# A change to a kernel

A Trainium2 kernel in Tile for eight cores. Each change is traced through the code before it is run; then its result is given, and at the end why.

## The inputs

From the reference program:

~~~python
D_MODEL = 1024
BATCH = 1
SEQ = 2048
DEPTH = 1
CONV_CH = D_MODEL // 4
CONV_GROUPS = 4
CONV_WIDTH = 31
RET_VDIM = 64
RET_KDIM = RET_VDIM // 2
RET_HEADS = (3 * D_MODEL // 8) // RET_VDIM
RET_CHUNK = 128
ATT_HDIM = 64
ATT_HEADS = (3 * D_MODEL // 8) // ATT_HDIM
DILATED_BRANCHES = ((128, 1), (512, 4), (2048, 16))
ATT_BLOCK = 128
N_BUCKETS = 32
MAX_DISTANCE = 2048
D_FF = 4 * D_MODEL
EPS = 1e-6
ROPE_BASE = 10000.0
NEG_INF = -1e30
RET_W = RET_HEADS * RET_VDIM
ATT_W = ATT_HEADS * ATT_HDIM
MIX_W = CONV_CH + RET_W + ATT_W
IN_SIZES = (2 * CONV_CH, RET_HEADS * RET_KDIM, RET_HEADS * RET_KDIM, RET_W, RET_W, ATT_W, ATT_W, ATT_W)
IN_W = sum(IN_SIZES)
IN_SPLITS = [sum(IN_SIZES[:i + 1]) for i in range(len(IN_SIZES) - 1)]
kernel_name = "hybrid_conv_retention_dilated_attn"
F32 = jnp.float32
_drawn_inputs = setup_float32
def setup_float32(seed: int = 0) -> dict:
    key = jax.random.key(0)
    ks = jax.random.split(key, 15)
    nrm = lambda k, shape: jax.random.normal(k, shape, F32)
    return {
        "x": nrm(ks[0], (BATCH, SEQ, D_MODEL)),
        "norm1_g": 1.0 + 0.02 * nrm(ks[1], (DEPTH, D_MODEL)),
        "w_in": nrm(ks[2], (DEPTH, D_MODEL, IN_W)) * D_MODEL ** -0.5,
        "conv_w": nrm(ks[3], (DEPTH, CONV_WIDTH, CONV_CH)) * CONV_WIDTH ** -0.5,
        "conv_b": 0.02 * nrm(ks[4], (DEPTH, CONV_CH)),
        "conv_g": 1.0 + 0.02 * nrm(ks[5], (DEPTH, CONV_CH)),
        "ret_g": 1.0 + 0.02 * nrm(ks[6], (DEPTH, RET_W)),
        "q_g": 1.0 + 0.02 * nrm(ks[7], (DEPTH, ATT_HDIM)),
        "k_g": 1.0 + 0.02 * nrm(ks[8], (DEPTH, ATT_HDIM)),
        "w_out": nrm(ks[9], (DEPTH, MIX_W, D_MODEL)) * MIX_W ** -0.5,
        "norm2_g": 1.0 + 0.02 * nrm(ks[10], (DEPTH, D_MODEL)),
        "w_ff1": nrm(ks[11], (DEPTH, D_MODEL, D_FF)) * D_MODEL ** -0.5,
        "w_ff2": nrm(ks[12], (DEPTH, D_FF, D_MODEL)) * D_FF ** -0.5,
        "rel_bias": 0.1 * nrm(ks[13], (N_BUCKETS, ATT_HEADS)),
    }
def setup_float32(seed=0):
    import zlib
    import numpy as np
    out = dict(_drawn_inputs(seed))
    spreads = {}
    factors = {'norm1_g': 3.174,
     'conv_b': 19.315,
     'conv_g': 60.84,
     'ret_g': 7.328,
     'q_g': 8.0,
     'k_g': 8.0,
     'norm2_g': 10.65,
     'rel_bias': 23.417}
    for name, (base, spread) in spreads.items():
        noise = np.random.default_rng([zlib.crc32(name.encode()), seed]).standard_normal(out[name].shape)
        drawn = base * np.exp(spread * noise) if base else spread * noise
        out[name] = __import__('jax').numpy.asarray(drawn.astype(out[name].dtype))
    for name, factor in factors.items():
        out[name] = (out[name] * factor).astype(out[name].dtype)
    return out
def setup_inputs():
    return {k: jnp.asarray(v).astype(jnp.bfloat16) for k, v in setup_float32(0).items()}
~~~

## The kernel

This version passes the check below. Parts that the changes do not touch are left out, as marked.

~~~python
import math
import ml_dtypes
import numpy as np
import concourse.bass as bass
from concourse import mybir
BF = mybir.dt.bfloat16
F32 = mybir.dt.float32
AF = mybir.ActivationFunctionType
ALU = mybir.AluOpType
AX = mybir.AxisListType
SEQ, D = 2048, 1024
NEG = -1.0e30
EPS = 1e-6
GROUPS = [list(range(8))]
C_CONV, C_RQ, C_RK, C_RV, C_RG, C_AQ, C_AK, C_AV = 0, 512, 704, 896, 1280, 1664, 2048, 2432
TA, TB, TCP, TD, TE, TN = 0, 384, 896, 1088, 1280, 1536
def input_shard_spec():
    return {}
def _bucket(dist):
    dist = np.asarray(dist)
    nf = np.maximum(dist, 1).astype(np.float32)
    large = 16 + (np.log(nf / np.float32(16)) / np.float32(math.log(2048 / 16)) * np.float32(16)).astype(np.int32)
    large = np.minimum(large, 31)
    return np.where(dist < 16, dist, large)
def _tables():
# ... lines 26 to 41 left out
        for s_ in range(2):
# ... lines 43 to 52 left out
    def put(c, base, dist, dil, ok):
        ok = ok & (dist >= 0) & (dist <= 128)
        b = _bucket(np.clip(dist, 0, 128) * dil)
        for n in range(len(dist)):
            if ok[n]:
                oh[c, b[n], base + n] = 1.0
            else:
                oh[c, 32, base + n] = NEG
# ... lines 61 to 72 left out
    ident = np.eye(128).astype(ml_dtypes.bfloat16)
    mats = np.concatenate([bo, ident], axis=1)
    return cst, dec, oh, mats
def kernel(tc, ins, outs):
    nc = tc.nc
    PE, V, A, G, SP = nc.tensor, nc.vector, nc.scalar, nc.gpsimd, nc.sync
# ... lines 79 to 83 left out
    NCST = cst_np.shape[2]
# ... lines 85 to 92 left out
    with tc.manual_schedule(engines={mybir.EngineType.SP, mybir.EngineType.Pool, mybir.EngineType.PE}), es:
        pp = es.enter_context(tc.sbuf_pool(name="persist", bufs=1))
        ps = es.enter_context(tc.psum_pool(name="ps", bufs=1))
        dr = es.enter_context(tc.tile_pool(name="dr", bufs=1, space=bass.MemoryType.DRAM))
        def mm_ps(shape=None, dt=F32):
            return ps.tile(shape or [128, 512], dt, tag="mm", bufs=2, name="mm")
        def cv_ps():
            return ps.tile([128, 512], F32, tag="cv", bufs=1, name="cv")
        def s_ps():
            return ps.tile([128, 1024], F32, tag="S", bufs=2, name="S")
        def tp_ps(shape):
            return ps.tile(shape, BF, tag="tp", bufs=1, name="tp")
        pid = SP.partition_id()
        vid = V.partition_id()
        A.add_instruction(mybir.InstLoadActFuncSet(act_func_set_id=6, name=nc.get_next_instruction_name(), engine=mybir.EngineType.Activation))
        xsp = pp.tile([128, 2, D], BF, name="xsp")
        wo = pp.tile([128, 8, D], BF, name="wo")
        mixT = pp.tile([128, 8, 256], BF, name="mixT")
        mats = pp.tile([128, 256], BF, name="mats_t")
        bones, ident = mats[:, 0:128], mats[:, 128:256]
        gall = pp.tile([128, 128], F32, name="gall")
        one = pp.tile([128, 1], F32, name="one")
        gal2 = pp.tile([128, 16], F32, name="gal2")
        epst = pp.tile([128, 1], F32, name="epst")
        st_ss = pp.tile([128, 8], F32, name="st_ss")
        st_ln = pp.tile([128, 8], F32, name="st_ln")
        st_r = pp.tile([128, 8], F32, name="st_r")
        junk = pp.tile([128, 512], BF, name="junk")
        junk2 = pp.tile([128, D], BF, name="junk2")
        ep = tc.tile_pool(name="early", bufs=1)
        ea = ep.__enter__()
        wp = tc.tile_pool(name="win", bufs=1, side="right")
        e = wp.__enter__()
        xs = e.tile([128, 2, D], BF, name="xs")
        xh = e.tile([32, D], BF, name="xh")
        cst = e.tile([128, NCST], F32, name="cst_t")
        oh = e.tile([33, TN], BF, tag="oh", name="oh_t")
        vecs = e.tile([128, 128], BF, name="vecs")
        vecs2 = e.tile([32, 128], BF, name="vecs2")
        relx = e.tile([33, 6], BF, name="relx")
# ... lines 133 to 137 left out
        wk = e.tile([128, 8, 384], BF, tag="wA", name="wk")
        wv = e.tile([128, 8, 384], BF, tag="wB", name="wv")
        wr = e.tile([128, 8, 768], BF, name="wr")
        wq = e.tile([128, 8, 384], BF, name="wq")
        wcv = e.tile([128, 8, 512], BF, name="wcv")
        decT = e.tile([128, 6, 128], BF, name="decT")
        def rows(dst, r0, n, ap):
            G.dma_start(out=dst[r0:r0 + n, :], in_=ap.rearrange("o (r f) -> (o r) f", f=128))
        for t in range(2):
            SP.dma_start(out=xs[:, t, :], in_=x_d[bass.ds(pid * 256 + 128 * t, 128), :])
        SP.dma_start(out=xh[:], in_=x_d[bass.ds(((pid + 7) % 8) * 256 + 224, 32), :])
        SP.dma_start(out=cst[:], in_=cst_d[bass.ds(pid, 1), :, :].rearrange("o p c -> (o p) c"))
        SP.dma_start(out=wk[:], in_=w_in[:, :, C_AK:C_AK + 384])
# ... lines 151 to 157 left out
        for r, n in ((8, "q_g"), (9, "k_g")):
            G.dma_start(out=vecs[r:r + 1, :].rearrange("o (two f) -> o two f", two=2), in_=ins[n][:, :].unsqueeze(1).to_broadcast([1, 2, 64]))
        G.dma_start(out=relx[0:32, :], in_=ins["rel_bias"][:, :])
        G.dma_start(out=vecs[32:94, :], in_=ins["conv_w"][0].rearrange("t (r f) -> (t r) f", f=128))
# ... lines 162 to 165 left out
        T = ea.tile([128, 1280, 6], BF, name="T")
        bdA = e.tile([128, 2, 4, 64], BF, name="bdA")
        bdB = e.tile([64, 2, 2, 64], BF, name="bdB")
# ... lines 169 to 171 left out
        def rstd(ss, ln, r):
            n = ss.shape[0]
            A.activation(ln, ss, AF.Ln, bias=epst[0:n, :])
            A.activation(r, ln, AF.Exp, scale=-0.5)
        def bc(ap, n):
            return ap.unsqueeze(2).to_broadcast([ap.shape[0], ap.shape[1], n])
        def sig(src, n, tag):
            ex = e.tile([128, 512], F32, tag="sig", bufs=3, name="sig")[:, 0:n]
            V.tensor_scalar(ex, src, -43.0, None, op0=ALU.max)
            A.activation(ex, ex, AF.Exp, scale=-1.0)
            A.activation(ex, ex, AF.Ln, bias=one[:])
            A.activation(ex, ex, AF.Exp, scale=-1.0)
            return ex
        V.memset(junk[:], 0.0)
        warm = mm_ps()
        for n in range(18):
            PE.matmul(warm[:], lhsT=junk[:, 0:128], rhs=junk[:, 0:512], start=True, stop=True)
        h, hh = xs, xh
        hT = e.tile([128, 8, 288], BF, name="hT")
        A.activation(junk2[:], xs[:, 0, :], AF.Square, scale=1.0 / 32, accum_out=st_ss[:, 0:1])
        rstd(st_ss[:, 0:1], st_ln[:, 0:1], st_r[:, 0:1])
        A.activation(junk2[:], xs[:, 1, :], AF.Square, scale=1.0 / 32, accum_out=st_ss[:, 1:2])
        rstd(st_ss[:, 1:2], st_ln[:, 1:2], st_r[:, 1:2])
        V.tensor_scalar(h[:, 0, :], xs[:, 0, :], st_r[:, 0:1], None, op0=ALU.mult)
        A.activation(junk2[0:32, :], xh[:], AF.Square, scale=1.0 / 32, accum_out=st_ss[0:32, 2:3])
        rstd(st_ss[0:32, 2:3], st_ln[0:32, 2:3], st_r[0:32, 2:3])
        V.tensor_scalar(h[:, 1, :], xs[:, 1, :], st_r[:, 1:2], None, op0=ALU.mult)
        V.tensor_scalar(hh[:], xh[:], st_r[0:32, 2:3], cst[0:32, 0:1], op0=ALU.mult, op1=ALU.mult)
        gtp = tp_ps([128, 128])
        PE.transpose(gtp[:], vecs[:], ident)
        V.tensor_copy(gall[:], gtp[:])
        kg8 = e.tile([128, 1], F32, name="kg8")
        V.tensor_scalar(kg8[:], gall[:, 8:9], 0.125, None, op0=ALU.mult)
        for k2 in range(4):
            tp = (tp_ps if k2 % 2 else lambda sh: mm_ps(sh, BF))([128, 2, 288])
            for k in range(2):
                kk = 2 * k2 + k
                for t in range(2):
                    PE.transpose(tp[:, k, 32 + 128 * t:160 + 128 * t], h[:, t, 128 * kk:128 * kk + 128], ident)
                PE.transpose(tp[:, k, 0:32], hh[:, 128 * kk:128 * kk + 128], ident[0:32, 0:32])
            V.tensor_scalar(hT[:, 2 * k2, :], tp[:, 0, :], gall[:, 2 * k2:2 * k2 + 1], None, op0=ALU.mult)
            A.activation(hT[:, 2 * k2 + 1, :], tp[:, 1, :], AF.Copy, scale=gall[:, 2 * k2 + 1:2 * k2 + 2])
        hTh = [hT[:, k, 32:288] for k in range(8)]
        hTp = [hT[:, k, 32:288].rearrange("p (j a r) -> p r a j", j=16, a=4) for k in range(8)]
        bt = mm_ps()
        for n in range(12):
            PE.matmul(bt[:, 6 * n:6 * n + 6], lhsT=oh[:, 128 * n:128 * n + 128], rhs=relx[:], start=True, stop=True)
        bts = e.tile([128, 12, 6], BF, name="bts")
        V.tensor_copy(bts[:].rearrange("p n h -> p (n h)"), bt[:, 0:72])
        kvall = e.tile([128, 8, 128], BF, name="kvall")
        kall = ea.tile([128, 8, 768], BF, name="kall")
        vall = dr.tile([SEQ, 384], BF, name="vall")
        dgs = []
        def diag(cb):
            dg = e.tile([128, 31, 128], BF, tag=("dg", "wB")[cb], name="dg")
            wrow = gall[:, 32:94].rearrange("p (t r) -> p t r", r=2)[:, :, cb]
            G.affine_select(dg[:], bc(wrow, 128), pattern=[[0, 31], [-1, 128]], compare_op=ALU.is_equal, fill=0.0, base=0, channel_multiplier=1)
            dgs.append(dg)
        diag(0)
        ccx = tc.collective(replica_groups=GROUPS, shared_outs=[kall[:], vall[:], kvall[:]], sems=3)
        cc = ccx.__enter__()
        def qk_proj(w):
            pq = s_ps()
            for b in range(3):
                for k in range(8):
                    PE.matmul(pq[:, 256 * b:256 * b + 256], lhsT=w[:, k, 128 * b:128 * b + 128], rhs=hTp[k], start=k == 0, stop=k == 7)
            sq = e.tile([128, 768], BF, tag="sq", bufs=1, name="sq")
            A.activation(sq[:, 0:512], pq[:, 0:512], AF.Square)
            A.activation(sq[:, 512:768], pq[:, 512:768], AF.Square)
            return pq, sq
        def qk_norm(st, dst, g, rev):
            pq, sq = st
            res = None
            for c0, n in ((0, 512), (512, 256)):
                pm = mm_ps()
                PE.matmul(pm[:, 0:n], lhsT=bones, rhs=sq[:, c0:c0 + n], start=True, stop=True)
                ln = e.tile([128, 512], F32, tag="sig", bufs=3, name="qln")
# ... lines 249 to 254 left out
        hc = e.tile([128, 2, 288], BF, name="hc")
        def glu_mm(cb):
            pg = s_ps()
            for half in (1, 0):
                for k in range(8):
                    PE.matmul(pg[:, 512 * half:512 * half + 288], lhsT=wcv[:, k, 256 * half + 128 * cb:256 * half + 128 * cb + 128], rhs=hT[:, k, :], start=k == 0, stop=k == 7)
            ex = sig(pg[:, 512:800], 288, "c")
            V.tensor_tensor(hc[:, cb, :], pg[:, 0:288], ex, op=ALU.mult)
        conv_st, conv_q = {}, []
        def conv_gen():
            for cb in range(2):
# ... lines 266 to 270 left out
                cv = e.tile([128, 256], F32, tag="cvb", bufs=2, name="cvb")
                A.activation(cv[:], pc[:, 0:256], AF.Identity, bias=gal2[:, 8 + cb:9 + cb])
                sq = e.tile([128, 256], BF, tag="csq", bufs=2, name="csq")
# ... lines 274 to 276 left out
        conv_it = conv_gen()
        def conv(n):
            for _ in range(n):
                next(conv_it, None)
        def conv_norm(cb):
            cv, sq = conv_st[cb]
            pm = mm_ps()
            PE.matmul(pm[:, 0:256], lhsT=bones, rhs=sq[:], start=True, stop=True)
            ln = e.tile([128, 512], F32, tag="sig", bufs=3, name="qln")[:, 0:256]
            A.activation(ln, pm[:, 0:256], AF.Ln, bias=epst[:])
            A.activation(ln, ln, AF.Exp, scale=-0.5)
            V.scalar_tensor_tensor(cv[:], in0=cv[:], scalar=gal2[:, 10 + cb:11 + cb], in1=ln, op0=ALU.mult, op1=ALU.mult)
            ex = sig(cv[:], 256, "c2")
            G.tensor_tensor(mixT[:, cb, :].rearrange("p (r n) -> p n r", r=4), cv[:].rearrange("p (n r) -> p n r", r=4), ex.rearrange("p (n r) -> p n r", r=4), op=ALU.mult)
        def tm(w, c0, n, t):
            pq = mm_ps()
            for k in range(8):
                PE.matmul(pq[:, 0:n], lhsT=hTh[k][:, 128 * t:128 * t + 128], rhs=w[:, k, c0:c0 + n], start=k == 0, stop=k == 7)
            return pq
        kT = ea.tile([128, 3, 256], BF, name="kT")
        qT = ea.tile([128, 3, 256], BF, name="qT")
        vh = ea.tile([128, 2, 384], BF, name="vh")
# ... lines 299 to 311 left out
        tbl = dr.tile([TN, 6], BF, name="tbl")
        SP.dma_start(out=tbl[:].rearrange("(n p) h -> p n h", p=128), in_=bts[:])
        wrg = e.tile([128, 8, 384], BF, tag="wA", name="wrg")
# ... lines 315 to 317 left out
        def skew(r0, n, col, width, off, dims):
            SP.dma_start(
                out=T[r0:r0 + n, col:col + width, :].rearrange("p w h -> p (w h)"),
                in_=bass.AP(tt, off * 6, dims + [[1, 6 * width]]))
        def skews(i):
            if i < 2:
                for rl in range(2):
                    skew(64 * rl, 64, 896 * i, 128, TA + 3 - 2 * i - rl, [[24, 4], [96, 16]])
                    skew(64 * rl, 64, 896 * i + 128, 256, TB + 3 - 2 * i - rl, [[24, 4], [96, 16]])
            else:
                for rl in range(2):
                    skew(64 * rl, 64, 384, 128, TCP, [[6, 4], [24, 16]])
                    skew(64 * rl, 64, 512, 128, TD, [[6, 4], [24, 16]])
                    for a in range(4):
                        skew(64 * rl + 16 * a, 16, 640 + 128 * (1 - a % 2), 128, TE, [[6, 16]])
# ... lines 333 to 335 left out
        rot = e.tile([128, 2, 2, 192], BF, name="rot")
        qd = e.tile([128, 2, 192], BF, name="qd")
        kd = e.tile([128, 2, 192], BF, name="kd")
        rv = e.tile([128, 2, 384], BF, name="rv")
        sg = e.tile([128, 2, 384], F32, name="sg")
        def rotary(t, pq):
            src = pq[:, 0:384].rearrange("p (h i) -> p h i", h=12)
            s4 = pq[:, 0:384].rearrange("p (h i two) -> p h i two", h=12, two=2)
            C = cst[:, 1 + 32 * t:33 + 32 * t].unsqueeze(1).to_broadcast([128, 12, 32])
            S = cst[:, 65 + 32 * t:97 + 32 * t].rearrange("p (i two) -> p i two", two=2)
            a = e.tile([128, 12, 32], F32, tag="rota", bufs=1, name="rota")
            b = e.tile([128, 12, 16, 2], F32, tag="rotb", bufs=1, name="rotb")
            V.tensor_tensor(a[:], src, C, op=ALU.mult)
            for two in range(2):
                V.tensor_tensor(b[:, :, :, two], s4[:, :, :, 1 - two], S[:, :, two].unsqueeze(1).to_broadcast([128, 12, 16]), op=ALU.mult)
            V.tensor_tensor(rot[:, t].rearrange("p w f -> p (w f)"), a[:].rearrange("p h i -> p (h i)"), b[:].rearrange("p h i two -> p (h i two)"), op=ALU.add)
            V.tensor_tensor(kd[:, t, :].rearrange("p (h i) -> p h i", h=6), rot[:, t, 1, :].rearrange("p (h i) -> p h i", h=6), bc(cst[:, 129:135], 32), op=ALU.mult)
        def qdec(t):
            G.tensor_tensor(qd[:, t, :].rearrange("p (h i) -> p h i", h=6), rot[:, t, 0, :].rearrange("p (h i) -> p h i", h=6), bc(cst[:, 135:141], 32), op=ALU.mult)
# ... lines 355 to 371 left out
        kvs = e.tile([128, 2, 128], F32, name="kvs")
# ... lines 373 to 375 left out
        kvc = e.tile([128, 128], BF, name="kvc")
        for s_ in range(2):
# ... lines 378 to 386 left out
        rTa = e.tile([128, 2, 3, 128], BF, name="rTa")
        rTb = e.tile([64, 2, 3, 128], BF, name="rTb")
        def rtrans(t):
            tp = (tp_ps if t else lambda sh: mm_ps(sh, BF))([128, 6, 128])
            for n, src in enumerate((rot[:, t, 0, :], rot[:, t, 1, :], qd[:, t, :])):
                PE.transpose(tp[:, n, :], src[:, 0:128], ident)
                PE.transpose(tp[0:64, 3 + n, :], src[:, 128:192], ident)
            V.tensor_copy(rTa[:, t], tp[:, 0:3])
            A.copy(rTb[:, t], tp[0:64, 3:6])
        scT = e.tile([128, 2, 6, 128], BF, tag="oh", name="scT")
        def scores(q):
            hs = [q, q + 4] if q < 2 else [q]
            pc = mm_ps()
            for n, hd in enumerate(hs):
                for t in range(2):
                    src = rTa if hd < 4 else rTb
                    rr = slice(32 * q, 32 * q + 32)
                    PE.matmul(pc[:, 256 * n + 128 * t:256 * n + 128 * t + 128], lhsT=src[rr, t, 1, :], rhs=src[rr, t, 0, :], start=True, stop=True)
            for n, hd in enumerate(hs):
                V.tensor_tensor(scT[:, :, hd, :], pc[:, 256 * n:256 * n + 256].rearrange("p (t i) -> p t i", t=2), decT[:, hd, :].unsqueeze(1).to_broadcast([128, 2, 128]), op=ALU.mult)
# ... lines 407 to 409 left out
        v16 = ea.tile([128, 16, 384], BF, name="v16")
        v4 = ea.tile([128, 2, 4, 384], BF, name="v4")
        v1 = ea.tile([128, 384], BF, name="v1")
        SP.dma_start(out=v1[:], in_=vall[bass.ds(prv * 256 + 128, 128), :])
        SP.dma_start(out=v4[:, 0].rearrange("p r f -> p (r f)"), in_=vall[bass.ds(pblk * 512, 512), :].rearrange("(j r) f -> j (r f)", r=4))
        SP.dma_start(out=v4[:, 1].rearrange("p r f -> p (r f)"), in_=vall[bass.ds(blk * 512, 512), :].rearrange("(j r) f -> j (r f)", r=4))
        SP.dma_start(out=v16[:].rearrange("p r f -> p (r f)"), in_=vall[:].rearrange("(j r) f -> j (r f)", r=16))
        def states():
            tmp = e.tile([128, 8, 128], F32, tag="pfx", name="pfx")
            G.tensor_tensor(tmp[:].rearrange("p r (s f) -> p (r s) f", s=2), kvall[:].rearrange("p r (s f) -> p (r s) f", s=2), bc(cst[:, 141:157], 64), op=ALU.mult)
            G.tensor_tensor(tmp[:, 0:4, :], tmp[:, 0:4, :], tmp[:, 4:8, :], op=ALU.add)
            G.tensor_tensor(tmp[:, 0:2, :], tmp[:, 0:2, :], tmp[:, 2:4, :], op=ALU.add)
            stt = e.tile([128, 2, 128], F32, name="stt")
            G.tensor_tensor(stt[:, 0, :], tmp[:, 0, :], tmp[:, 1, :], op=ALU.add)
            for s_ in range(2):
                V.scalar_tensor_tensor(stt[:, 1, 64 * s_:64 * s_ + 64], in0=stt[:, 0, 64 * s_:64 * s_ + 64], scalar=cst[:, 157 + s_:158 + s_], in1=kvs[:, 0, 64 * s_:64 * s_ + 64], op0=ALU.mult, op1=ALU.add)
            for q in range(4):
                rr = slice(32 * q, 32 * q + 32)
                V.tensor_copy(bdA[rr, :, q, :], stt[rr, :, 0:64])
                if q < 2:
                    V.tensor_copy(bdB[rr, :, q, :], stt[rr, :, 64:128])
        ro = e.tile([128, 2, 384], BF, name="ro")
        def gate_mm(t):
            pg = tm(wrg, 0, 384, t)
            ex = sig(pg[:, 0:384], 384, "g")
            V.tensor_tensor(sg[:, t, :], pg[:, 0:384], ex, op=ALU.mult)
        def ret_out(t):
            po = mm_ps()
            for hd in range(6):
                PE.matmul(po[:, 64 * hd:64 * hd + 64], lhsT=scT[:, t, hd, :], rhs=rv[:, t, 64 * hd:64 * hd + 64], start=hd == 0, stop=False, skip_group_check=True)
            PE.matmul(po[:, 0:256], lhsT=rTa[:, t, 2, :], rhs=bdA[:, t].rearrange("p q f -> p (q f)"), start=False, stop=False, skip_group_check=True)
            PE.matmul(po[:, 256:384], lhsT=rTb[:, t, 2, :], rhs=bdB[:, t].rearrange("p q f -> p (q f)"), start=False, stop=True, skip_group_check=True)
            sq = e.tile([128, 384], F32, tag="rsq", bufs=1, name="rsq")
            A.activation(sq[:], po[:, 0:384], AF.Square, scale=0.125)
            rs = e.tile([128, 3, 6], F32, tag="rs", bufs=2, name="rs")
            V.tensor_reduce(rs[:, 0, :], sq[:].rearrange("p (h f) -> p h f", h=6), axis=AX.X, op=ALU.add)
            rstd(rs[:, 0, :], rs[:, 1, :], rs[:, 2, :])
            G.tensor_tensor(sg[:, t, :].rearrange("p (h f) -> p h f", h=6), sg[:, t, :].rearrange("p (h f) -> p h f", h=6), bc(rs[:, 2, :], 64), op=ALU.mult)
            V.tensor_tensor(ro[:, t, :], po[:, 0:384], sg[:, t, :], op=ALU.mult)
        def ret_T():
            tp = tp_ps([128, 3, 256])
            for b in range(3):
                for t in range(2):
                    PE.transpose(tp[:, b, 128 * t:128 * t + 128], ro[:, t, 128 * b:128 * b + 128], ident)
            for b in range(3):
                V.tensor_scalar(mixT[:, 2 + b, :].rearrange("p (r n) -> p n r", r=4), tp[:, b, :].rearrange("p (n r) -> p n r", r=4), gal2[:, 12 + b:13 + b], None, op0=ALU.mult)
        ao = ea.tile([128, 2, 384], BF, name="ao")
        nm = ea.tile([128, 12], F32, name="nm")
        sm = ea.tile([128, 12], F32, name="sm")
        rc = ea.tile([128, 12], F32, name="rc")
        kv_ = kall[:].rearrange("p r (b t) -> p r b t", b=3)
        st_P, st_T = {}, {}
        def att_s(u):
            i, hd = divmod(u, 6)
            pr, b = slice(64 * (hd % 2), 64 * (hd % 2) + 64), hd // 2
            o1, o4, o16 = (0, 384, 640) if i == 0 else (512, 0, 256)
            S = s_ps()
            lq = qT[pr, b, 128 * i:128 * i + 128]
            PE.matmul(S[:, o1 + 128:o1 + 384], lhsT=lq, rhs=kT[pr, b, :].rearrange("p (r a j) -> p j a r", r=4, a=4), start=True, stop=True)
            PE.matmul(S[:, o1:o1 + 128], lhsT=lq, rhs=k1_[pr, b, :].rearrange("p (r a j) -> p j a r", r=4, a=4)[:, 8:16], start=True, stop=True)
            for pc_ in range(2):
                for rl in range(2):
                    r = 2 * i + rl
                    PE.matmul(S[64 * rl:64 * rl + 64, o4 + 128 * pc_:o4 + 128 * pc_ + 128], lhsT=qT[pr, b, 64 * r:64 * r + 64],
                              rhs=k4_[pr, pc_, :, b, 64 * r:64 * r + 64].rearrange("p R (a j) -> p R j a", a=4), start=True, stop=True)
            for g in range(4):
                c0 = 128 * i + 32 * g
                k0 = 128 * i + 64 * (g // 2) + 32 * (1 - g % 2)
                PE.matmul(S[32 * g:32 * g + 32, o16:o16 + 256], lhsT=qT[pr, b, c0:c0 + 32],
                          rhs=kv_[pr, :, b, k0:k0 + 32].rearrange("p R (s j) -> p s R j", s=2), start=True, stop=True)
            return S
        def att_red(u, S):
            i, hd = divmod(u, 6)
            ns = ea.tile([128, 896], F32, tag="ns", bufs=2, name="ns")
            V.tensor_tensor_reduce(out=ns[:], in0=S[:, 0:896], in1=T[:, 384 * i:384 * i + 896, hd], scale=-1.0, scalar=3.0e38, op0=ALU.add, op1=ALU.min, accum_out=nm[:, u:u + 1])
            return ns
        def att_exp(u, ns):
            P = ea.tile([128, 896], BF, tag="P", bufs=3, name="P")
            A.activation(P[:], ns[:], AF.Exp, bias=nm[:, u:u + 1], scale=-1.0, accum_out=sm[:, u:u + 1])
            st_P[u] = P
        def att_t(u):
            P = st_P[u]
            tp = tp_ps([128, 7, 128])
            for n in range(7):
                PE.transpose(tp[:, n, :], P[:, 128 * n:128 * n + 128], ident)
            return tp
        def att_pt(u, tp):
            PTa = ea.tile([128, 5, 128], BF, tag="PTa", bufs=2, name="PTa")
            PTb = ea.tile([128, 2, 128], BF, tag="PTb", bufs=2, name="PTb")
            A.copy(PTa[:], tp[:, 0:5])
            V.tensor_copy(PTb[:], tp[:, 5:7])
            st_T[u] = [PTa[:, n, :] for n in range(5)] + [PTb[:, n, :] for n in range(2)]
        def step(u, nc_=0):
            S = att_s(u + 2) if u + 2 < 12 else None
            conv(nc_)
            tp = att_t(u) if 0 <= u < 12 else None
            ns = att_red(u + 2, S) if S is not None else None
            if tp is not None:
                att_pt(u, tp)
            if ns is not None:
                att_exp(u + 2, ns)
            if u >= 1:
                att_v(u - 1)
        def att_v(u):
            i, hd = divmod(u, 6)
            c1, c4, c16 = (0, 3, 5) if i == 0 else (4, 0, 2)
            PT = st_T[u]
            V.reciprocal(rc[:, u:u + 1], sm[:, u:u + 1])
            po = mm_ps()
            f = slice(64 * hd, 64 * hd + 64)
            PE.matmul(po[:, 0:64], lhsT=PT[c1], rhs=v1[:, f], start=True, stop=False, skip_group_check=True)
            for n in range(2):
                PE.matmul(po[:, 0:64], lhsT=PT[c1 + 1 + n], rhs=vh[:, n, f], start=False, stop=False, skip_group_check=True)
            for n in range(2):
                for rl in range(2):
                    PE.matmul(po[64 * rl:64 * rl + 64, 0:64], lhsT=PT[c4 + n][:, 64 * rl:64 * rl + 64], rhs=v4[:, n, 2 * i + rl, f], start=False, stop=False, skip_group_check=True)
            for s_ in range(2):
                for g in range(4):
                    rho = 4 * (2 * (1 - g % 2) + s_) + 2 * i + g // 2
                    PE.matmul(po[32 * g:32 * g + 32, 0:64], lhsT=PT[c16 + s_][:, 32 * g:32 * g + 32], rhs=v16[:, rho, f], start=False, stop=s_ == 1, skip_group_check=True)
            V.tensor_scalar(ao[:, i, f], po[:, 0:64], rc[:, u:u + 1], None, op0=ALU.mult)
            if hd == 5:
                tp = tp_ps([128, 3, 128])
                for b in range(3):
                    PE.transpose(tp[:, b, :], ao[:, i, 128 * b:128 * b + 128], ident)
                for rl in range(2):
                    dst = mixT[:, 5:8, 128 * i + 64 * rl:128 * i + 64 * rl + 64].rearrange("p b (j a) -> p b a j", a=4)
                    src = tp[:, :, 64 * rl:64 * rl + 64][:, :, ::-1].rearrange("p b (a j) -> p b a j", a=4)
                    if rl:
                        A.copy(dst, src)
                    else:
                        V.tensor_copy(dst, src)
        k4 = ea.tile([128, 2, 2, 768], BF, name="k4")
        k1 = ea.tile([128, 1, 768], BF, name="k1")
        for pc_, base in ((0, (vid // 2 + 3) % 4), (1, vid // 2)):
            V.tensor_copy(k4[:, pc_], kall[:, bass.ds(base * 2, 2), :])
        V.tensor_copy(k1[:], kall[:, bass.ds((vid + 7) % 8, 1), :])
        k4_ = k4[:].rearrange("p c r (b t) -> p c r b t", b=3)
        k1_ = k1[:].rearrange("p o (b t) -> p (o b) t", b=3)
        SP.dma_start(out=wo[:], in_=w_out)
        for r in range(4):
            SP.dma_start(out=xsp[64 * (r % 2):64 * (r % 2) + 64, r // 2, :], in_=x_d[bass.ds(pid * 256, 256), :].rearrange("(n r) d -> r n d", r=4)[r])
        gate_mm(0)
        gate_mm(1)
        states()
        fill = {
            0: lambda: (rtrans(0), rtrans(1)),
            1: lambda: (scores(0), scores(1)),
            2: lambda: (scores(2), scores(3)),
            3: lambda: conv_norm(0),
            4: lambda: ret_out(0),
            5: lambda: ret_out(1),
            7: ret_T,
            8: lambda: conv_norm(1),
        }
        for u in range(-2, 9):
            step(u, (7 if u < 2 else 5))
            if u in fill:
                fill[u]()
        wp.__exit__(None, None, None)
        mp = es.enter_context(tc.tile_pool(name="mid", bufs=1, side="right", reuse_waits="tile"))
        x2 = mp.tile([128, 2, D], F32, name="x2")
        h2 = mp.tile([128, 2, D], BF, name="h2")
        h2T = mp.tile([128, 8, 256], BF, name="h2T")
        w2p = es.enter_context(tc.tile_pool(name="w2a", bufs=1, side="right", reuse_waits="tile"))
        w1p = tc.tile_pool(name="w1", bufs=1, side="right", reuse_waits="tile")
        w1q = w1p.__enter__()
        w1, w2 = [], []
        slots = [w1q.tile([128, 8, 512], BF, name=f"w1_{j}") for j in range(8)]
        for j, q in enumerate((0, 4, 5, 6, 3, 7, 1, 2)):
            SP.dma_start(out=slots[q][:], in_=w_ff1[:, :, 512 * j:512 * j + 512])
            w1.append(slots[q])
        for j in range(3):
            t_ = w2p.tile([128, 4, 1024], BF, name=f"w2_{j}")
            (SP.dma_start(out=t_[:], in_=w_ff2[:, 4 * j:4 * j + 4, :]))
            w2.append(t_)
        def outproj(t, hf):
            pr_ = mm_ps()
            cs = slice(512 * hf, 512 * hf + 512)
            for k in range(8):
                PE.matmul(pr_[:], lhsT=mixT[:, k, 128 * t:128 * t + 128], rhs=wo[:, k, cs], start=k == 0, stop=k == 7)
            V.tensor_tensor(x2[:, t, cs], pr_[:], xsp[:, t, cs], op=ALU.add)
            A.copy(h2[:, t, cs], x2[:, t, cs])
        def h2tr(t, hf):
            tp = (tp_ps if hf else lambda sh: mm_ps(sh, BF))([128, 4, 128])
            for k in range(4):
                PE.transpose(tp[:, k, :], h2[:, t, 512 * hf + 128 * k:512 * hf + 128 * k + 128], ident)
            V.tensor_tensor(h2T[:, 4 * hf:4 * hf + 4, 128 * t:128 * t + 128], tp[:], bc(gal2[:, 4 * hf:4 * hf + 4], 128), op=ALU.mult)
        def outproj1(k0, k1_, st=[]):
            if not st:
                st.append(s_ps())
            pr_ = st[0]
            for hf in range(2):
                cs = slice(512 * hf, 512 * hf + 512)
                for k in range(k0, k1_):
                    PE.matmul(pr_[:, cs], lhsT=mixT[:, k, 128:256], rhs=wo[:, k, cs], start=k == 0, stop=k == 7)
                if k1_ == 8:
                    V.tensor_tensor(x2[:, 1, cs], pr_[:, cs], xsp[:, 1, cs], op=ALU.add)
                    A.copy(h2[:, 1, cs], x2[:, 1, cs])
        fill = {9: lambda: outproj(0, 0), 10: lambda: (outproj(0, 1), h2tr(0, 0)), 11: lambda: (outproj1(0, 5), h2tr(0, 1))}
        for u in range(9, 13):
            step(u)
            if u in fill:
                fill[u]()
        outproj1(5, 8)
        for hf in range(2):
            h2tr(1, hf)
        ep.__exit__(None, None, None)
        lp = es.enter_context(tc.tile_pool(name="late", bufs=1, reuse_waits="tile"))
        for j in range(3, 8):
            t_ = lp.tile([128, 4, 1024], BF, name=f"w2_{j}")
            (SP.dma_start(out=t_[:], in_=w_ff2[:, 4 * j:4 * j + 4, :]))
            w2.append(t_)
        for t in range(2):
            A.activation(junk2[:], x2[:, t, :], AF.Square, scale=1.0 / 32, accum_out=st_ss[:, 4 + t:5 + t])
            A.activation(st_ln[:, 4 + t:5 + t], st_ss[:, 4 + t:5 + t], AF.Ln, bias=epst[:])
            A.activation(st_r[:, 4 + t:5 + t], st_ln[:, 4 + t:5 + t], AF.Exp, scale=-1.0)
        act = lp.tile([128, 32, 256], BF, name="act")
        for f2 in range(16):
            pf = mm_ps()
            for n in range(2):
                f = 2 * f2 + n
                for k in range(8):
                    PE.matmul(pf[:, 256 * n:256 * n + 256], lhsT=w1[f // 4][:, k, 128 * (f % 4):128 * (f % 4) + 128], rhs=h2T[:, k, :], start=k == 0, stop=k == 7)
            rl_ = lp.tile([128, 512], F32, tag="relu", bufs=2, name="relu")
            A.activation(rl_[:], pf[:], AF.Relu)
            V.tensor_tensor(act[:, 2 * f2:2 * f2 + 2, :].rearrange("p f t -> p (f t)"), rl_[:], rl_[:], op=ALU.mult)
        w1p.__exit__(None, None, None)
        op_ = es.enter_context(tc.tile_pool(name="outp", bufs=1, side="right", reuse_waits="tile"))
        pieces = [(0, 0, 512), (0, 512, 512), (1, 0, 512), (1, 512, 256), (1, 768, 256)]
        ost = [op_.tile([128, p[2]], BF, name=f"ost{n}") for n, p in enumerate(pieces)]
        og = [op_.tile([128, 8, p[2]], BF, name=f"og{n}") for n, p in enumerate(pieces)]
        with tc.collective(replica_groups=GROUPS, shared_outs=[o[:] for o in og], sems=len(pieces)) as cc:
            for n, (t, c0, w) in enumerate(pieces):
                po = s_ps()
                cs = slice(c0, c0 + w)
                for f in range(32):
                    PE.matmul(po[:, 0:w], lhsT=act[:, f, 128 * t:128 * t + 128], rhs=w2[f // 4][:, f % 4, cs], start=f == 0, stop=f == 31)
                V.scalar_tensor_tensor(ost[n][:], in0=po[:, 0:w], scalar=st_r[:, 4 + t:5 + t], in1=x2[:, t, cs], op0=ALU.mult, op1=ALU.add)
                inc = cc.remote_dma_broadcast_einops(og[n][:], ost[n][:], remote_sem=cc.sems[n], repeat="R p f -> S p R f")
                cc.wait_inc(cc.sems[n], inc, acquire=[og[n][:]])
                for rl in range(2):
                    SP.dma_start(out=out_v[2 * t + rl][:, :, cs], in_=og[n][64 * rl:64 * rl + 64])
~~~

## The check

Each version is built for the chip and then run in the instruction-level simulator with its race detector on. The run must end, and the outputs must be finite and agree with the reference within bounds. A version can fail by a data race, a semaphore race, a deadlock, NaN or inf, wrong values, a read of memory that it has not written, or a refusal by the build. The simulator fills memory that was never written with NaN and refuses most reads of bytes that still belong to an earlier tile. Tile gives a tile its slot at its first write; tiles of one tag take their slots in the order in which the code first writes them, while other ready work may be reordered; a deadlock over slots is found when the kernel is built.

## Change 1, to the kernel above

~~~diff
--- before.py
+++ after.py
@@ -459,86 +459,85 @@
         rc = ea.tile([128, 12], F32, name="rc")
         kv_ = kall[:].rearrange("p r (b t) -> p r b t", b=3)
         st_P, st_T = {}, {}
-        def att_s(u):
-            i, hd = divmod(u, 6)
-            pr, b = slice(64 * (hd % 2), 64 * (hd % 2) + 64), hd // 2
+        def att_s(p):
+            i, b = divmod(p, 3)
+            Ss = [s_ps(), s_ps()]
             o1, o4, o16 = (0, 384, 640) if i == 0 else (512, 0, 256)
-            S = s_ps()
-            lq = qT[pr, b, 128 * i:128 * i + 128]
-            PE.matmul(S[:, o1 + 128:o1 + 384], lhsT=lq, rhs=kT[pr, b, :].rearrange("p (r a j) -> p j a r", r=4, a=4), start=True, stop=True)
-            PE.matmul(S[:, o1:o1 + 128], lhsT=lq, rhs=k1_[pr, b, :].rearrange("p (r a j) -> p j a r", r=4, a=4)[:, 8:16], start=True, stop=True)
+            rows_ = [(S, slice(64 * n, 64 * n + 64)) for n, S in enumerate(Ss)]
+            for S, pr in rows_:
+                PE.matmul(S[:, o1 + 128:o1 + 384], lhsT=qT[pr, b, 128 * i:128 * i + 128], rhs=kT[pr, b, :].rearrange("p (r a j) -> p j a r", r=4, a=4), start=True, stop=True)
+            for S, pr in rows_:
+                PE.matmul(S[:, o1:o1 + 128], lhsT=qT[pr, b, 128 * i:128 * i + 128], rhs=k1_[pr, b, :].rearrange("p (r a j) -> p j a r", r=4, a=4)[:, 8:16], start=True, stop=True)
             for pc_ in range(2):
-                for rl in range(2):
-                    r = 2 * i + rl
-                    PE.matmul(S[64 * rl:64 * rl + 64, o4 + 128 * pc_:o4 + 128 * pc_ + 128], lhsT=qT[pr, b, 64 * r:64 * r + 64],
-                              rhs=k4_[pr, pc_, :, b, 64 * r:64 * r + 64].rearrange("p R (a j) -> p R j a", a=4), start=True, stop=True)
-            for g in range(4):
-                c0 = 128 * i + 32 * g
-                k0 = 128 * i + 64 * (g // 2) + 32 * (1 - g % 2)
-                PE.matmul(S[32 * g:32 * g + 32, o16:o16 + 256], lhsT=qT[pr, b, c0:c0 + 32],
-                          rhs=kv_[pr, :, b, k0:k0 + 32].rearrange("p R (s j) -> p s R j", s=2), start=True, stop=True)
-            return S
-        def att_red(u, S):
-            i, hd = divmod(u, 6)
-            ns = ea.tile([128, 896], F32, tag="ns", bufs=2, name="ns")
-            V.tensor_tensor_reduce(out=ns[:], in0=S[:, 0:896], in1=T[:, 384 * i:384 * i + 896, hd], scale=-1.0, scalar=3.0e38, op0=ALU.add, op1=ALU.min, accum_out=nm[:, u:u + 1])
-            return ns
-        def att_exp(u, ns):
-            P = ea.tile([128, 896], BF, tag="P", bufs=3, name="P")
-            A.activation(P[:], ns[:], AF.Exp, bias=nm[:, u:u + 1], scale=-1.0, accum_out=sm[:, u:u + 1])
-            st_P[u] = P
+                for S, pr in rows_:
+                    for rl in range(2):
+                        r = 2 * i + rl
+                        PE.matmul(S[64 * rl:64 * rl + 64, o4 + 128 * pc_:o4 + 128 * pc_ + 128], lhsT=qT[pr, b, 64 * r:64 * r + 64],
+                                  rhs=k4_[pr, pc_, :, b, 64 * r:64 * r + 64].rearrange("p R (a j) -> p R j a", a=4), start=True, stop=True)
+            for S, pr in rows_:
+                for g in range(4):
+                    c0 = 128 * i + 32 * g
+                    k0 = 128 * i + 64 * (g // 2) + 32 * (1 - g % 2)
+                    PE.matmul(S[32 * g:32 * g + 32, o16:o16 + 256], lhsT=qT[pr, b, c0:c0 + 32],
+                              rhs=kv_[pr, :, b, k0:k0 + 32].rearrange("p R (s j) -> p s R j", s=2), start=True, stop=True)
+            return Ss
+        def att_soft(p, Ss):
+            for n in range(2):
+                u = 2 * p + n
+                i, hd = divmod(u, 6)
+                ns = ea.tile([128, 896], F32, tag="ns", bufs=2, name="ns")
+                V.tensor_tensor_reduce(out=ns[:], in0=Ss[n][:, 0:896], in1=T[:, 384 * i:384 * i + 896, hd], scale=-1.0, scalar=3.0e38, op0=ALU.add, op1=ALU.min, accum_out=nm[:, u:u + 1])
+                P = ea.tile([128, 896], BF, tag="P", bufs=4, name="P")
+                A.activation(P[:], ns[:], AF.Exp, bias=nm[:, u:u + 1], scale=-1.0, accum_out=sm[:, u:u + 1])
+                st_P[u] = P
         def att_t(u):
-            P = st_P[u]
-            tp = tp_ps([128, 7, 128])
+            tp = tp_ps([128, 7, 128]) if u % 2 == 0 else mm_ps([128, 7, 128], BF)
             for n in range(7):
-                PE.transpose(tp[:, n, :], P[:, 128 * n:128 * n + 128], ident)
-            return tp
-        def att_pt(u, tp):
-            PTa = ea.tile([128, 5, 128], BF, tag="PTa", bufs=2, name="PTa")
-            PTb = ea.tile([128, 2, 128], BF, tag="PTb", bufs=2, name="PTb")
-            A.copy(PTa[:], tp[:, 0:5])
-            V.tensor_copy(PTb[:], tp[:, 5:7])
-            st_T[u] = [PTa[:, n, :] for n in range(5)] + [PTb[:, n, :] for n in range(2)]
-        def step(u, nc_=0):
-            S = att_s(u + 2) if u + 2 < 12 else None
-            conv(nc_)
-            tp = att_t(u) if 0 <= u < 12 else None
-            ns = att_red(u + 2, S) if S is not None else None
-            if tp is not None:
-                att_pt(u, tp)
-            if ns is not None:
-                att_exp(u + 2, ns)
-            if u >= 1:
-                att_v(u - 1)
-        def att_v(u):
-            i, hd = divmod(u, 6)
+                PE.transpose(tp[:, n, :], st_P[u][:, 128 * n:128 * n + 128], ident)
+            PT = ea.tile([128, 7, 128], BF, tag="PT", bufs=4, name="PT")
+            if u % 2:
+                A.copy(PT[:], tp[:])
+            else:
+                V.tensor_copy(PT[:], tp[:])
+            st_T[u] = PT
+        def att_v(p):
+            po = mm_ps()
+            i, b = divmod(p, 3)
             c1, c4, c16 = (0, 3, 5) if i == 0 else (4, 0, 2)
-            PT = st_T[u]
-            V.reciprocal(rc[:, u:u + 1], sm[:, u:u + 1])
-            po = mm_ps()
-            f = slice(64 * hd, 64 * hd + 64)
-            PE.matmul(po[:, 0:64], lhsT=PT[c1], rhs=v1[:, f], start=True, stop=False, skip_group_check=True)
-            for n in range(2):
-                PE.matmul(po[:, 0:64], lhsT=PT[c1 + 1 + n], rhs=vh[:, n, f], start=False, stop=False, skip_group_check=True)
-            for n in range(2):
-                for rl in range(2):
-                    PE.matmul(po[64 * rl:64 * rl + 64, 0:64], lhsT=PT[c4 + n][:, 64 * rl:64 * rl + 64], rhs=v4[:, n, 2 * i + rl, f], start=False, stop=False, skip_group_check=True)
-            for s_ in range(2):
-                for g in range(4):
-                    rho = 4 * (2 * (1 - g % 2) + s_) + 2 * i + g // 2
-                    PE.matmul(po[32 * g:32 * g + 32, 0:64], lhsT=PT[c16 + s_][:, 32 * g:32 * g + 32], rhs=v16[:, rho, f], start=False, stop=s_ == 1, skip_group_check=True)
-            V.tensor_scalar(ao[:, i, f], po[:, 0:64], rc[:, u:u + 1], None, op0=ALU.mult)
-            if hd == 5:
-                tp = tp_ps([128, 3, 128])
-                for b in range(3):
-                    PE.transpose(tp[:, b, :], ao[:, i, 128 * b:128 * b + 128], ident)
-                for rl in range(2):
-                    dst = mixT[:, 5:8, 128 * i + 64 * rl:128 * i + 64 * rl + 64].rearrange("p b (j a) -> p b a j", a=4)
-                    src = tp[:, :, 64 * rl:64 * rl + 64][:, :, ::-1].rearrange("p b (a j) -> p b a j", a=4)
-                    if rl:
-                        A.copy(dst, src)
-                    else:
-                        V.tensor_copy(dst, src)
+            V.reciprocal(rc[:, 2 * p:2 * p + 2], sm[:, 2 * p:2 * p + 2])
+            for m in range(2):
+                PT = st_T[2 * p + m]
+                f = slice(64 * (2 * b + m), 64 * (2 * b + m) + 64)
+                o = slice(64 * m, 64 * m + 64)
+                PE.matmul(po[:, o], lhsT=PT[:, c1, :], rhs=v1[:, f], start=m == 0, stop=False, skip_group_check=True)
+                for n in range(2):
+                    PE.matmul(po[:, o], lhsT=PT[:, c1 + 1 + n, :], rhs=vh[:, n, f], start=False, stop=False, skip_group_check=True)
+                for n in range(2):
+                    for rl in range(2):
+                        PE.matmul(po[64 * rl:64 * rl + 64, o], lhsT=PT[:, c4 + n, 64 * rl:64 * rl + 64], rhs=v4[:, n, 2 * i + rl, f], start=False, stop=False, skip_group_check=True)
+                for s_ in range(2):
+                    for g in range(4):
+                        rho = 4 * (2 * (1 - g % 2) + s_) + 2 * i + g // 2
+                        PE.matmul(po[32 * g:32 * g + 32, o], lhsT=PT[:, c16 + s_, 32 * g:32 * g + 32], rhs=v16[:, rho, f], start=False, stop=s_ == 1, skip_group_check=True)
+            V.tensor_tensor(ao[:, i, 128 * b:128 * b + 128].rearrange("p (m f) -> p m f", m=2), po[:, 0:128].rearrange("p (m f) -> p m f", m=2), bc(rc[:, 2 * p:2 * p + 2], 64), op=ALU.mult)
+        def att_o(i, b):
+            tp = tp_ps([128, 128])
+            PE.transpose(tp[:], ao[:, i, 128 * b:128 * b + 128], ident)
+            dst = mixT[:, 5 + b, 128 * i:128 * i + 128].rearrange("p (rl j a) -> p rl a j", rl=2, a=4)
+            src = tp[:].rearrange("p (rl x) -> p rl x", rl=2)[:, :, ::-1].rearrange("p rl (a j) -> p rl a j", a=4)
+            for rl in range(2):
+                V.tensor_copy(dst[:, rl], src[:, rl])
+        def step(p, between=()):
+            Ss = att_s(p + 1) if p < 5 else None
+            if Ss:
+                att_soft(p + 1, Ss)
+            for f_ in between:
+                f_()
+            if 0 <= p < 6:
+                att_t(2 * p)
+                att_t(2 * p + 1)
+            if p >= 1:
+                att_v(p - 1)
         k4 = ea.tile([128, 2, 2, 768], BF, name="k4")
         k1 = ea.tile([128, 1, 768], BF, name="k1")
         for pc_, base in ((0, (vid // 2 + 3) % 4), (1, vid // 2)):
@@ -552,20 +551,29 @@
         gate_mm(0)
         gate_mm(1)
         states()
-        fill = {
-            0: lambda: (rtrans(0), rtrans(1)),
-            1: lambda: (scores(0), scores(1)),
-            2: lambda: (scores(2), scores(3)),
-            3: lambda: conv_norm(0),
-            4: lambda: ret_out(0),
-            5: lambda: ret_out(1),
-            7: ret_T,
-            8: lambda: conv_norm(1),
-        }
-        for u in range(-2, 9):
-            step(u, (7 if u < 2 else 5))
-            if u in fill:
-                fill[u]()
+        step(-1)
+        conv(5)
+        rtrans(0)
+        conv(3)
+        rtrans(1)
+        conv(4)
+        step(0, [lambda: conv(3), lambda: scores(0), lambda: conv(2)])
+        scores(1)
+        conv(4)
+        step(1, [lambda: scores(2), lambda: conv(2)])
+        scores(3)
+        conv(7)
+        step(2, [lambda: conv_norm(0)])
+        ret_out(0)
+        conv(8)
+        step(3)
+        ret_out(1)
+        conv(8)
+        for b in range(3):
+            att_o(0, b)
+        step(4, [lambda: conv(20)])
+        conv_norm(1)
+        ret_T()
         wp.__exit__(None, None, None)
         mp = es.enter_context(tc.tile_pool(name="mid", bufs=1, side="right", reuse_waits="tile"))
         x2 = mp.tile([128, 2, D], F32, name="x2")
@@ -606,11 +614,16 @@
                 if k1_ == 8:
                     V.tensor_tensor(x2[:, 1, cs], pr_[:, cs], xsp[:, 1, cs], op=ALU.add)
                     A.copy(h2[:, 1, cs], x2[:, 1, cs])
-        fill = {9: lambda: outproj(0, 0), 10: lambda: (outproj(0, 1), h2tr(0, 0)), 11: lambda: (outproj1(0, 5), h2tr(0, 1))}
-        for u in range(9, 13):
-            step(u)
-            if u in fill:
-                fill[u]()
+        step(5)
+        outproj(0, 0)
+        outproj(0, 1)
+        att_o(1, 0)
+        step(6)
+        outproj1(0, 5)
+        att_o(1, 1)
+        h2tr(0, 0)
+        h2tr(0, 1)
+        att_o(1, 2)
         outproj1(5, 8)
         for hf in range(2):
             h2tr(1, hf)
~~~

### Trace

1. The diff, hunk by hunk.
 - `att_s(p)`: takes both S tiles at once, for a head pair; reads `qT`, `kT`, `k1_`, `k4_`, `kv_`.
 - `att_soft` replaces `att_red` and `att_exp`: `ns` bufs=2 as before, `P` bufs 3 to 4.
 - `att_t`: even units use tag tp, odd units tag mm. Tag `PT` [128,7,128] bufs=4 replaces `PTa` [128,5,128] bufs=2 and `PTb` [128,2,128] bufs=2.
 - `att_v(p)`: both heads in one mm bank, columns 0:64 and 64:128. `att_o(i, b)` is split out, one block per tp tile.
 - `step`, the fill order and the `conv` counts are rewritten; the tail calls steps 5 and 6, `outproj`, `att_o` and `h2tr`.

2. PSUM slots in `att_s`. An S tile is 1024 fp32 = 4096 B = 2 banks, so two slots take 4 banks; mm 2, cv 1, tp 1 make 8. The tags are unchanged. `step(-1)` writes both S slots for pair 0. `step(0)` writes them again, after `att_soft(0)` has issued both reads `in0=Ss[n][:, 0:896]`. The last use is pair 5 in `step(4)`; `outproj1` then takes one S tile. Each reader stands earlier in the program than the next writer, so no slot cycle forms.

3. Do the interleaved heads put two row tiles into one bank? `rows_` pairs `Ss[0]` with partitions 0:64 and `Ss[1]` with 64:128. Within one S tile every matmul has the same row start. For i=0 the columns are 0:384, 384:640 as two pieces of 128 (384:512 and 512:640), and 640:896. For i=1 they are 512:896, 0:256 and 256:512. No output crosses column 512, so each stays in one bank. The pair map gives u = 2p + n, hd = 2b + n, which matches the old `64 * (hd % 2)`. The slices are sound.

4. Accumulation in `att_v`. For m=0 the first matmul has `start=m == 0`, M=128, into columns 0:64. The Trainium skill's PSUM page says this clears the bits of the whole 2 KiB bank on every quadrant written, here all four. For m=1 the first matmul has start=False onto columns 64:128 with clear bits: it overwrites and sets them. The v4 and v16 matmuls of m=1 then add. The m=0 group is complete by then, and nothing clears it. The sums are right.

5. Operands of the new copies. `mm_ps([128, 7, 128], BF)` is 1792 B in a 2048 B bank. The output of `att_v` is `V.tensor_tensor` with one PSUM input, `po`, and `bc(rc[:, 2 * p:2 * p + 2], 64)` from SBUF.

6. `att_o` layout. The old source for each rl was 64 columns reversed, then (a j), into (j a). The new `dst` splits 128 columns as (rl j a) with j=16, and `src` reverses x inside each rl. These are the same elements.

7. Rotation and order by trips.
 - Units 0 and 1 fill P slots 0 and 1; units 2 and 3 fill 2 and 3 in `step(0)` before `att_t(0)`. Units 4 and 5, in `step(1)`, reuse the slots that `att_t(0)` and `att_t(1)` have read.
 - PT units 4 and 5, in `step(2)`, reuse what `att_v(0)` read in `step(1)`.
 - `att_v(2)` is in `step(3)`, before `att_o(0, b)`. `att_v(3)` is in `step(5)-1`.
 - Correction of that last label: `att_v(3)` is in `step(4)`, `att_v(4)` in `step(5)`, `att_v(5)` in `step(6)`. `att_o(1,0)`, `att_o(1,1)` and `att_o(1,2)` each come after their pairs, and `outproj1(5, 8)` after all of them.

8. Conv counts. The old code advances 4·7 + 2·5 = 38 before `conv_norm(0)` and 63 before `conv_norm(1)`. The new code advances 12, 17, 21, 23, 30 before `conv_norm(0)` and 66 before `conv_norm(1)`. Is `conv_st[0]` set after 30? The yields in `conv_gen`, and any earlier `conv` calls, are left out, so this stays open.

9. SBUF growth. `P` adds one buffer of 896·2 = 1792 B. `PT` is 4·1792 = 7168 B against 2·1280 + 2·512 = 3584 B, adding 3584. Growth in pool "early" is 5376 B per partition. Is there room for it?

10. The tail state, where "early" is still open: `ep.__exit__` comes after the "mid", "w2a" and "w1" pools are entered.
 - persist: xsp 4096, wo 16384, mixT 4096, mats 512, gall 512, junk 1024, junk2 2048 = 28672. Small tiles, padded to 32 B (one, gal2, epst, three st_), add 224: 28896.
 - early, before: T 15360, kall 12288, kT, qT and vh 4608, v16 12288, v4 6144, v1 768, ao 1536, nm, sm and rc 192, ns 7168, P 5376, PTa and PTb 3584, k4 6144, k1 1536 = 76992.
 - right side: x2 8192, h2 4096, h2T 4096, three w2 24576, eight w1 65536 = 106496.
 The sum before is 212384 B. The Trainium skill's SBUF page gives 224 KiB less 16 KiB of descriptor scratch, 208 KiB = 212992 B. The passing kernel has 608 B spare. The new sum is 217760 B, which is 4768 B over. Any "early" or persist tile in the left-out lines only adds to this.

11. The earlier state, as a cross-check, with pool "win" in place of the tail pools.
 - Inputs and weights: xs and xh 6144, cst about 640, oh 3072, vecs, vecs2 and relx 544, wA 6144, wB 7936 (sized by `dg`), dg 7936, wr 12288, wq 6144, wcv 8192, decT 1536: 60576.
 - bdA and bdB 1536, sig 6144, hT 4608, kg8 and bts 192, kvall 2048, sq 1536, hc 1152, cvb 2048, csq 1024: 80864.
 - rot, qd, kd and rv 4608, sg 3072, rota and rotb 3072, kvs and kvc 1280, rTa and rTb 3072, pfx 4096, stt 1024, ro 1536, rsq 1536, rs 192: 104352.
 With 28896 and 76992 the sum is 210240 B before and 215616 B after, again over 212992, by 2624 B. NCST is not printed, but at least 159 columns are used.

12. Could the tail pools avoid the overlap? `reuse_waits="tile"` concerns waits on space freed by "win", and `wp.__exit__` does free that. "early" is not freed: steps 5 and 6 still write P and PT from it after `slots = [...]` takes all eight w1 tiles. Both sides of SBUF are therefore held together, and the excess stands.

13. Weighing. The dataflow, slot rotation and PSUM rules close on the printed lines. The open conv count depends on unseen lines. The space excess is certain on every schedule and is met during the build, when the pools are laid out. The forecast is that the build refuses the kernel for lack of SBUF: 5376 B are added where the tail had 608 B left.

Verdict before the run: the build refuses it (chance of passing: 7 in 100).

### Result

The version was refused by the build.

~~~text
ValueError: Not enough space for pool "win" with 101.90625 kb per partition, max_allocated=0 in MemoryType.SB. There was 99.1875 kb per partition left
Pool allocated at kernel.py:152
~~~

## Trying a fix

Steps 9 to 11 found it. The message's 101.90625 kb for "win" is exactly step 11's 104352 B; only 101568 B were left. Steps 9 and 10 count 5376 B for `P` and `PT`; `P` needs three buffers, `PT` two, with their readers issued before rewriting.

~~~diff
--- before.py
+++ after.py
@@ -488,5 +488,5 @@
                 ns = ea.tile([128, 896], F32, tag="ns", bufs=2, name="ns")
                 V.tensor_tensor_reduce(out=ns[:], in0=Ss[n][:, 0:896], in1=T[:, 384 * i:384 * i + 896, hd], scale=-1.0, scalar=3.0e38, op0=ALU.add, op1=ALU.min, accum_out=nm[:, u:u + 1])
-                P = ea.tile([128, 896], BF, tag="P", bufs=4, name="P")
+                P = ea.tile([128, 896], BF, tag="P", bufs=3, name="P")
                 A.activation(P[:], ns[:], AF.Exp, bias=nm[:, u:u + 1], scale=-1.0, accum_out=sm[:, u:u + 1])
                 st_P[u] = P
@@ -495,5 +495,5 @@
             for n in range(7):
                 PE.transpose(tp[:, n, :], st_P[u][:, 128 * n:128 * n + 128], ident)
-            PT = ea.tile([128, 7, 128], BF, tag="PT", bufs=4, name="PT")
+            PT = ea.tile([128, 7, 128], BF, tag="PT", bufs=2, name="PT")
             if u % 2:
                 A.copy(PT[:], tp[:])
@@ -530,13 +530,13 @@
         def step(p, between=()):
             Ss = att_s(p + 1) if p < 5 else None
-            if Ss:
-                att_soft(p + 1, Ss)
             for f_ in between:
                 f_()
+            if p >= 1:
+                att_v(p - 1)
             if 0 <= p < 6:
                 att_t(2 * p)
                 att_t(2 * p + 1)
-            if p >= 1:
-                att_v(p - 1)
+            if Ss:
+                att_soft(p + 1, Ss)
         k4 = ea.tile([128, 2, 2, 768], BF, name="k4")
         k1 = ea.tile([128, 1, 768], BF, name="k1")
~~~

`P` returns to 5376 B and `PT` takes 3584 B, so "early" regains its passing size, in the tail too. `att_v(p - 1)` now reads `PT` before `att_t` rewrites it, and `att_t` reads `P` before `att_soft` rewrites it. The softmax is now written behind the fillers, yet S keeps its order. The size reported for "win" includes `rsq`, which `ret_out` first requests after `conv_norm(0)`, so the open conv count did not stop tracing. An unseen scheduling fault remains possible; a pass is likely. Chance of passing: 85 in 100.

The patched version passed the check.

The run confirms that everything now fits and that the rewritten attention agrees with the reference; it was not run on a chip. The patch cures the fault and keeps the head pairs. It gives up writing the next softmax ahead of the fillers, `att_v` and the transposes. "`P` needs three buffers" is false: with `att_t` before `att_soft`, two units are live at most, so two would do.

## Why change 1 failed

Pools held together must fit in the space per partition. That rule comes from the message; the limit of 208 KiB comes from the Trainium skill's SBUF page. "win" is entered while "persist" and "early" are held, and "early" is still held beside the tail pools. Before the change 2592 B were spare at "win" and 448 B in the tail, and these protected the kernel.

On a chip. The build refuses this version, so no program exists and nothing reaches a chip.

The trace in hindsight. The forecast was right. Steps 9 and 11 decided it: the growth of 5376 B, and the pool that fails. The message also settles step 11's "cst about 640".

Step 11 is false at "by 2624 B": the shortage is 2784 B, since 160 B more is held than the printed tiles give. Step 10 is false at "608 B spare" and "4768 B over": with those 160 B they are 448 B and 4928 B. Step 12 is false at "steps 5 and 6 still write P and PT": `att_soft` last writes P in `step(4)`, `step(5)` writes only PT through `att_t`, and `step(6)` writes neither. Its conclusion that "early" is still held stands, because PT is still read there and `rc` and `ao` are still written. Step 13 repeats "608 B left", and rests on the tail, while the message stops at "win".

Step 8's doubt about `conv_norm(0)` after 30 advances rests on left-out lines. The patched version keeps that count and passes, which closes it for the simulator.

To carry over. When a change adds tiles or buffers, or enlarges a tag, in any pool, sum every set of pools held together at each pool entry, starting with the earliest, and compare the growth with the bytes left there.
